# A change to a kernel

A Trainium2 kernel in Tile for eight cores. Each change is traced through the code before it is run; then its result is given, and at the end why.

## The inputs

From the reference program:

~~~python
D_MODEL = 2048
BATCH = 1
SEQ = 1024
DEPTH = 1
CHUNK = 64
EPS = 1e-6
D_A = D_MODEL // 2
A_HEADS = 8
A_DK = D_A // A_HEADS
A_DV = D_A // A_HEADS
D_B = D_MODEL // 2
CONV_W = 3
N_BRANCH = 2
IN_SIZES = (D_A, D_A, D_A, D_A, D_B, D_B, D_B, D_B)
IN_COLS = sum(IN_SIZES)
kernel_name = "hgrn2_shortconv_gated_hybrid"
_drawn_inputs = setup_float32
def setup_float32(seed: int = 0) -> dict:
    key = jax.random.key(0)
    ks = jax.random.split(key, 16)
    f32 = jnp.float32
    nrm = lambda k, shape, scale: (jax.random.normal(k, shape, f32) * scale)
    return {
        "x": nrm(ks[0], (BATCH, SEQ, D_MODEL), 1.0),
        "c": nrm(ks[1], (BATCH, D_MODEL), 1.0),
        "w_ada": nrm(ks[2], (DEPTH, D_MODEL, 3 * D_MODEL), D_MODEL ** -0.5),
        "b_ada": nrm(ks[3], (DEPTH, 3 * D_MODEL), 0.02),
        "g_pre": 1.0 + nrm(ks[4], (DEPTH, D_MODEL), 0.02),
        "w_in": nrm(ks[5], (DEPTH, D_MODEL, IN_COLS), D_MODEL ** -0.5),
        "lb_logits": nrm(ks[6], (DEPTH + 1, D_A), 0.1),
        "g_head_a": 1.0 + nrm(ks[7], (DEPTH, A_DV), 0.02),
        "conv_w": nrm(ks[8], (DEPTH, CONV_W, D_B), CONV_W ** -0.5),
        "conv_b": nrm(ks[9], (DEPTH, D_B), 0.02),
        "w_up_a": nrm(ks[10], (DEPTH, D_A, D_MODEL), D_A ** -0.5),
        "w_up_b": nrm(ks[11], (DEPTH, D_B, D_MODEL), D_B ** -0.5),
        "w_merge": nrm(ks[12], (DEPTH, D_MODEL, N_BRANCH * D_MODEL), D_MODEL ** -0.5),
        "b_merge": nrm(ks[13], (DEPTH, N_BRANCH * D_MODEL), 0.02),
        "w_o": nrm(ks[14], (DEPTH, D_MODEL, D_MODEL), D_MODEL ** -0.5),
        "g_post": 1.0 + nrm(ks[15], (DEPTH, D_MODEL), 0.02),
    }
def setup_float32(seed=0):
    import zlib
    import numpy as np
    out = dict(_drawn_inputs(seed))
    spreads = {}
    factors = {'g_pre': 3.018,
     'lb_logits': 3.998,
     'g_head_a': 64.0,
     'conv_b': 37.842,
     'b_merge': 8.0,
     'g_post': 14.766}
    for name, (base, spread) in spreads.items():
        noise = np.random.default_rng([zlib.crc32(name.encode()), seed]).standard_normal(out[name].shape)
        drawn = base * np.exp(spread * noise) if base else spread * noise
        out[name] = __import__('jax').numpy.asarray(drawn.astype(out[name].dtype))
    for name, factor in factors.items():
        out[name] = (out[name] * factor).astype(out[name].dtype)
    return out
def setup_inputs():
    return {k: jnp.asarray(v).astype(jnp.bfloat16) for k, v in setup_float32(0).items()}
~~~

## The kernel

This version passes the check below.

~~~python
from concourse import mybir
import concourse.bass as bass
from concourse.libnrt import ArmIdentity, get_fabric
from concourse.masks import make_identity
BF = mybir.dt.bfloat16
F32 = mybir.dt.float32
U16 = mybir.dt.uint16
A = mybir.AluOpType
AF = mybir.ActivationFunctionType
G = [list(range(8))]
EPS = 1e-6
D = 2048
KT = 16
def input_shard_spec():
    ax = ("core_a", "core_b", "hbm")
    return {
        "w_up_a": (None, None, ax),
        "w_up_b": (None, None, ax),
        "g_head_a": (None, None),
    }
def kernel(tc, ins, outs):
    nc = tc.nc
    out = outs[0]
    x = ins["x"][0]
    w_ada = ins["w_ada"][0]
    w_in = ins["w_in"][0]
    w_merge = ins["w_merge"][0]
    w_o = ins["w_o"][0]
    pid = nc.sync.partition_id()
    with tc.sbuf_pool(name="sb", bufs=1) as sb, tc.sbuf_pool(name="wk", bufs=1) as wk, \
            tc.psum_pool(name="ps", bufs=1) as pp:
        def slot(i, shape, name, dt=BF):
            return sb.tile(shape, dt, name=name, tag=f"t{i}")
        def big(name, shape=None, dt=F32):
            return pp.tile(shape or [128, 512], dt, name=name, tag="big", bufs=4)
        def tr(name, shape, dt):
            return pp.tile(shape, dt, name=name, tag="tr", bufs=2)
        def sc(name, shape, dt=F32):
            return pp.tile(shape, dt, name=name, tag="sc", bufs=1)
        def ob(name, shape, dt=F32):
            return pp.tile(shape, dt, name=name, tag="ob", bufs=1)
        nosync = mybir.DependencyInfo(mybir.DependencyClass.NoSync, mybir.DependencyReason.DATA)
        sync = mybir.DependencyInfo(mybir.DependencyClass.Sync, mybir.DependencyReason.DATA)
        last = {}
        def keep(key, one):
            if key in last:
                tc.add_manual_dep(one.ins, last[key].ins.name, nosync, reason="issue order")
            last[key] = one
            return one
        def ld(out, in_):
            return keep("ld", nc.sync.dma_start(out=out, in_=in_))
        def ln_exp_tables():
            tc.add_manual_dep(nc.scalar.preload_act_table_set("natural_log_exp_and_others").ins, last["act"].ins.name, nosync,
                              reason="table order")
        def act(*a, **k):
            return keep("act", nc.scalar.activation(*a, **k))
        last["act"] = nc.scalar.preload_act_table_set("natural_log_exp_and_others")
        vec = sb.tile([16, 128], BF, name="vec")
        vecb = sb.tile([16, 128], BF, name="vecb")
        vecc = sb.tile([4, 128], BF, name="vecc")
        xr = [slot(12, [128, D], "xr0"), slot(13, [128, D], "xr1"), slot(14, [128, 512], "xr2"), slot(18, [128, D], "xr3")]
        nc.scalar.dma_start(out=vec[:, :], in_=ins["c"][0].rearrange("(r p) -> r p", p=128))
        for i in range(2):
            ld(xr[i][:], x[128 * i:128 * i + 128, :])
        ld(vecb[:, :], ins["g_pre"][0].rearrange("(r p) -> r p", p=128))
        ada = [slot(j, [128, 4, 512], f"ada{j}") for j in range(3)]
        ada += [slot(3, [128, 2, 512], "ada3"), slot(7, [128, 2, 512], "ada4")]
        ada_v = w_ada.rearrange("(k p) e -> p k e", p=128)
        ld(ada[0][:], ada_v[:, 0:4, bass.ds(pid * 512, 512)])
        ld(vecc[:, :], ins["b_ada"][0][bass.ds(pid * 512, 512)].rearrange("(r p) -> r p", p=128))
        for t, k in ((ada[1], 4), (ada[2], 8), (ada[3], 12), (ada[4], 14)):
            ld(t[:], ada_v[:, k:k + t.shape[1], bass.ds(pid * 512, 512)])
        def ada_k(k):
            return ada[k // 4][:, k % 4, :] if k < 12 else ada[k // 2 - 3][:, k % 2, :]
        for g in range(4):
            ld(xr[2][32 * g:32 * g + 32, :], x[256:512, 512 * g:512 * g + 512][bass.ds(pid * 32, 32), :])
        wm = [slot(8 + j, [128, 4, 2, 256], f"wm{j}") for j in range(4)]
        wm_v = w_merge.rearrange("(k p) (b e) -> p k b e", p=128, b=2)
        def after(load, event):
            tc.add_manual_dep(load.ins, event.ins.name, sync, reason="the exchange takes the DMA engines first")
            return load
        def load_wm(j, b):
            return ld(wm[j][:, :, b, :], wm_v[:, 4 * j:4 * j + 4, b, bass.ds(pid * 256, 256)])
        for j in range(2):
            load_wm(j, 0)
        ident = sb.tile([128, 128], BF, name="ident")
        make_identity(nc, ident[:])
        ones = sb.tile([128, 128], BF, name="ones")
        nc.gpsimd.memset(ones[:], 1.0)
        onef = wk.tile([128, 128], F32, name="onef", tag="b")
        nc.gpsimd.memset(onef[:], 1.0)
        eps = sb.tile([128, 1], F32, name="eps")
        nc.vector.memset(eps[:], EPS)
        pm = sb.tile([128, 128], F32, name="pm")
        nc.gpsimd.memset(pm[:], 0.0)
        for s in (-96, -64, -32, 0, 32, 64, 96):
            nc.gpsimd.affine_select(out=pm[:], in_=pm[:], compare_op=A.not_equal, fill=1.0, base=s,
                                    pattern=[[-1, 128]], channel_multiplier=1)
        pmb = sb.tile([128, 128], BF, name="pmb")
        nc.gpsimd.tensor_copy(pmb[:], pm[:])
        def dv(one):
            return keep("dve", one)
        vps = sc("vps", [128, 16], BF)
        nc.tensor.transpose(vps[:], vec[:], ident[0:16, 0:16])
        Vc = sb.tile([128, 16], F32, name="Vc")
        dv(nc.vector.tensor_copy(Vc[:], vps[:]))
        ce = sb.tile([128, 16], F32, name="ce")
        act(ce[:], Vc[:], AF.Exp, scale=-1.0)
        cd = sb.tile([128, 16], F32, name="cd")
        dv(nc.vector.tensor_scalar(cd[:], ce[:], 1.0, None, A.add))
        cr = sb.tile([128, 16], F32, name="cr")
        dv(nc.vector.reciprocal(cr[:], cd[:]))
        cs = sb.tile([128, 16, 2], BF, name="cs")
        dv(nc.vector.tensor_tensor(cs[:, :, 0], cr[:], Vc[:], A.mult))
        c2 = sb.tile([128, 16], F32, name="c2")
        dv(nc.vector.tensor_tensor(c2[:], cr[:], Vc[:], A.mult))
        dv(nc.vector.tensor_tensor(cs[:, :, 1], c2[:], cs[:, :, 0], A.subtract))
        xT = [big(f"xT{j}", [128, 4, 256], BF) for j in range(4)]
        for i in range(2):
            for k in range(KT):
                nc.tensor.transpose(xT[k // 4][:, k % 4, 128 * i:128 * i + 128], xr[i][:, 128 * k:128 * k + 128], ident[:])
        vpb = tr("vpb", [128, 16], BF)
        nc.tensor.transpose(vpb[:], vecb[:], ident[0:16, 0:16])
        V = sb.tile([128, 16], F32, name="V")
        nc.scalar.copy(V[:], vpb[:])
        facs = sb.tile([128, 32], F32, name="facs")
        nc.gpsimd.memset(facs[:, 0:16], 1.0)
        nc.gpsimd.tensor_copy(facs[:, 16:32], V[:])
        offs = sb.tile([128, 8], F32, name="offs")
        nc.gpsimd.memset(offs[:, 0:4], 0.0)
        nc.gpsimd.memset(offs[:, 4:8], 1.0)
        fac = sb.tile([128, 4], F32, name="fac")
        pool_pid = nc.gpsimd.partition_id()
        nc.gpsimd.tensor_copy(fac[:], facs[:, bass.ds(pool_pid * 4, 4)])
        off = sb.tile([128, 1], F32, name="off")
        nc.gpsimd.tensor_copy(off[:], offs[:, bass.ds(pool_pid, 1)])
        mps = ob("mps", [128, 4])
        def mps_part(lo, hi):
            for k in range(lo, hi):
                for c in range(4):
                    for p in range(2):
                        one = nc.tensor.matmul(mps[:, c:c + 1], ada_k(k)[:, 128 * c:128 * c + 128], cs[:, k, p:p + 1],
                                               start=(k == 0 and c == 0 and p == 0), stop=False, skip_group_check=True)
                        if k == lo and c == 0 and p == 0 and lo:
                            pe(one)
                if k == 0:
                    for c in range(4):
                        nc.tensor.matmul(mps[:, c:c + 1], vecc[:], ident[0:4, c:c + 1], start=False, stop=False,
                                         skip_group_check=True)
            return one
        one = mps_part(0, 1)
        last["pe"] = one
        dg = wk.tile([128, 4, 128], F32, name="dg", tag="lf")
        rps = sc("rps", [128, 449])
        Rt = wk.tile([128, 448], F32, name="Rt", tag="th")
        xR = sb.tile([128, KT, 256], F32, name="xR", tag="ys1")
        ss = [sb.tile([128, 1], F32, name=f"xss{i}") for i in range(4)]
        COL = [0, 128, 256, 384]
        ROWS = [128, 128, 128, 64]
        junks = [slot((15, 16, 17, 16)[i], [128, 512 if i == 2 else D], f"junk{i}") for i in range(4)]
        def sq(i):
            rows = ROWS[i]
            junk = junks[i]
            if i != 1:
                act(junk[0:rows, :], xr[i][0:rows, :], AF.Square, accum_out=ss[i][0:rows, :])
            else:
                dv(nc.vector.scalar_tensor_tensor(junk[0:rows, :], xr[i][0:rows, :], 1.0, xr[i][0:rows, :],
                                                  A.mult, A.mult, accum_out=ss[i][0:rows, :]))
        def rstd(i):
            rstd_a(i)
            rstd_b(i)
        xrs = {}
        def rstd_a(i):
            rows = ROWS[i]
            ln = sb.tile([128, 1], F32, name=f"xln{i}")
            total = ss[i]
            if i == 2:
                total = rps[:, 448:449]
                pe(nc.tensor.matmul(total, pm[:], ss[2][:], start=True, stop=True, skip_group_check=True))
            act(ln[0:rows, :], total[0:rows, :], AF.Ln, scale=1.0 / D, bias=eps[0:rows, :])
            rs = sb.tile([128, 1], F32, name=f"xrs{i}")
            act(rs[0:rows, :], ln[0:rows, :], AF.Exp, scale=-0.5)
            xrs[i] = rs
        def rstd_b(i):
            rstd_dg(i)
            rstd_mm(i)
        dgb = [wk.tile([128, 2, 128], BF, name=f"dgb{i}") for i in range(2)]
        def rstd_dg(i):
            rows, rs = ROWS[i], xrs[i]
            eye = ident[0:rows, 0:rows]
            if i < 2:
                dv(nc.vector.tensor_scalar(dg[0:rows, i, 0:rows], eye, rs[0:rows, 0:1], None, A.mult))
            else:
                hi, lo = (dgb[i - 2][0:rows, j, 0:rows] for j in range(2))
                dv(nc.vector.tensor_scalar(hi, eye, rs[0:rows, 0:1], None, A.mult))
                dv(nc.vector.scalar_tensor_tensor(lo, eye, rs[0:rows, 0:1], hi, A.mult, A.subtract))
        def rstd_mm(i):
            rows = ROWS[i]
            o = rps[:, COL[i]:COL[i] + rows]
            if i < 2:
                pe(nc.tensor.matmul(o, onef[0:rows, :], dg[0:rows, i, 0:rows], start=True, stop=True, skip_group_check=True))
            else:
                for j in range(2):
                    pe(nc.tensor.matmul(o, ones[0:rows, :], dgb[i - 2][0:rows, j, 0:rows], start=(j == 0), stop=(j == 1),
                                        skip_group_check=True))
        def pe(one):
            return keep("pe", one)
        xTo = [tr("xToA", [128, 4, 128], BF), tr("xToB", [128, KT, 64], BF)]
        xRo = [sb.tile([128, KT, 32], F32, name="xRoA", tag="ys0"), slot(15, [128, KT, 64], "xRoB", F32)]
        def own_t(i):
            rows = ROWS[2 + i]
            for k in range(4 if i == 0 else KT):
                pe(nc.tensor.transpose(xTo[i][:, k, :], xr[2 + i][0:rows, 128 * k:128 * k + 128], ident[0:rows, 0:rows]))
        def own_r(i):
            lo, rows = COL[2 + i], ROWS[2 + i]
            dv(nc.vector.tensor_copy(Rt[:, lo:lo + rows], rps[:, lo:lo + rows]))
            if i == 0:
                dv(nc.vector.tensor_tensor(xRo[0][:].rearrange("p (g j) t -> p g j t", g=4),
                                           xTo[0][:].rearrange("p j (g t) -> p g j t", g=4),
                                           Rt[:, lo:lo + 128].rearrange("p (g t) -> p g t", g=4).unsqueeze(2)
                                           .to_broadcast([128, 4, 4, 32]), A.mult))
            else:
                dv(nc.vector.tensor_tensor(xRo[1][:], xTo[1][:],
                                           Rt[:, lo:lo + rows].unsqueeze(1).to_broadcast([128, KT, rows]), A.mult))
        sq(0)
        sq(1)
        rstd(0)
        rstd(1)
        dv(nc.vector.tensor_copy(Rt[:, 0:256], rps[:, 0:256]))
        def xr_part(j):
            dv(nc.vector.tensor_tensor(xR[:, 4 * j:4 * j + 4, :], xT[j][:],
                                       Rt[:, 0:256].unsqueeze(1).to_broadcast([128, 4, 256]), A.mult))
        xs = slot(16, [128, 4, 256], "xs")
        keep("act", nc.scalar.copy(xs[:], xT[3][:]))
        nc.gpsimd.tensor_tensor(xR[:, 12:16, :], xs[:], Rt[:, 0:256].unsqueeze(1).to_broadcast([128, 4, 256]), A.mult)
        for j in range(2):
            xr_part(j)
        one = mps_part(1, KT)
        pe(one)
        mymod = sb.tile([128, 4], F32, name="mymod")
        mod_made = dv(nc.vector.scalar_tensor_tensor(mymod[:], mps[:], off[:, 0:1], fac[:], A.add, A.mult))
        xr_part(2)
        mod = sb.tile([128, 8, 4], F32, name="mod")
        with tc.collective(replica_groups=G, shared_outs=[mod[:]], sems=2) as mc:
            recv, sent = mc.sems
            inc = mc.remote_dma_broadcast_einops(mod[:], mymod[:], remote_sem=recv, repeat="R p f -> S p R f", local_sem=sent)
            mc.wait_inc(recv, inc, acquire=[mod[:]])
        after(load_wm(2, 0), mod_made)
        load_wm(3, 0)
        for j in range(4):
            load_wm(j, 1)
        warm = big("warm")
        def fill(n, w=512):
            for _ in range(n):
                pe(nc.tensor.matmul(warm[:, 0:w], ident[:], ada[2][:, 3, 0:w], start=True, stop=True))
        own_t(0)
        sq(2)
        fill(1, 384)
        rstd_a(2)
        fill(2)
        fill(1, 128)
        modf = mod[:].rearrange("p r f -> p (r f)")
        gs = modf[:, 16:32]
        hT = [sb.tile([128, 8, KT, 32], BF, name=f"hT{q}", tag=f"H{q}") for q in range(4)]
        h0v = hT[0][:].rearrange("p a b c -> p (a b c)").rearrange("p (k t) -> p k t", t=256)
        first = {(b, c): big(f"mps{b}{c}") for b in range(2) for c in range(2)}
        def merge_mm(ps, h, qq, b, ks):
            for k in ks:
                for c in range(2):
                    one = nc.tensor.matmul(ps[b, c][:, 256 * qq:256 * qq + 256], wm[k // 4][:, k % 4, b, 128 * c:128 * c + 128],
                                           hk(2 * h + qq, k), start=(k == 0), stop=(k == KT - 1))
            return one
        def hk(q, k):
            return h0v[:, k, :] if q == 0 else hT[q][:, :, k, :]
        for k in range(KT):
            if k in (1, 5, 8, 10):
                nc.gpsimd.tensor_scalar(h0v[:, k, :], xR[:, k, :], gs[:, k:k + 1], modf[:, k:k + 1], A.mult, A.add)
            elif k in (3, 6, 9, 11, 13):
                act(h0v[:, k, :], xR[:, k, :], AF.Identity, scale=gs[:, k:k + 1], bias=modf[:, k:k + 1])
            else:
                dv(nc.vector.tensor_scalar(h0v[:, k, :], xR[:, k, :], gs[:, k:k + 1], modf[:, k:k + 1], A.mult, A.add))
            if k == 2:
                rstd_dg(2)
                last["pe"] = pe(merge_mm(first, 0, 0, 0, range(0, 3)))
                rstd_mm(2)
            if k == 7:
                own_r(0)
        hown = sb.tile([128, 3, KT, 32], BF, name="hown", tag="xres")
        ht = wk.tile([128, KT, 32], F32, name="ht", tag="bm")
        for eng, lo, hi in ((nc.gpsimd, 8, KT), (nc.vector, 0, 8)):
            ks = slice(lo, hi)
            ht1 = eng.tensor_tensor(ht[:, ks], xRo[0][:, ks], gs[:, ks].unsqueeze(2).to_broadcast([128, hi - lo, 32]), A.mult)
            h_made = eng.tensor_tensor(hown[:, 0, ks], ht[:, ks], modf[:, lo:hi].unsqueeze(2).to_broadcast([128, hi - lo, 32]),
                                       A.add)
            if eng is nc.vector:
                dv(ht1)
                dv(h_made)
        mc.wait_inc(sent, nc.gpsimd.remote_dma_broadcast_local_sem_inc, acquire_for_writing=[mymod[:]], block_collective=True)
        def own_rows():
            own_t(1)
            rstd_mm(3)
            own_r(1)
        def own_h():
            for k in range(KT):
                o, i = hown[:, 1:3, k, :], xRo[1][:, k, :].rearrange("p (q t) -> p q t", q=2)
                if k % 2:
                    act(o, i, AF.Identity, scale=gs[:, k:k + 1], bias=modf[:, k:k + 1])
                else:
                    dv(nc.vector.tensor_scalar(o, i, gs[:, k:k + 1], modf[:, k:k + 1], A.mult, A.add))
        def send_h(qs):
            with tc.collective(replica_groups=G, shared_outs=[hT[q][:] for q in qs], sems=1) as cc:
                (recv,) = cc.sems
                inc = 0
                for q in qs:
                    inc += cc.remote_dma_broadcast_einops(hT[q][:], hown[:, q - 1], remote_sem=recv,
                                                          repeat="R p k t -> S p R k t")
                cc.wait_inc(recv, inc, acquire=[hT[q][:] for q in qs])
        send_h((1,))
        cmask = sb.tile([128, 4, 128], BF, name="cmask")
        nc.gpsimd.memset(cmask[:], 1.0)
        nc.gpsimd.affine_select(out=cmask[:], in_=cmask[:], compare_op=A.is_ge, fill=0.0, base=0,
                                pattern=[[0, 4], [1, 128]], channel_multiplier=-1)
        nc.gpsimd.memset(cmask[0:64, :, 64:128], 0.0)
        smask = sb.tile([128, 512], BF, name="smask")
        nc.gpsimd.memset(smask[:], 1.0)
        nc.gpsimd.memset(smask[:].rearrange("p (c t) -> p c t", t=64)[:, :, 0:1], 0.0)
        at = sb.tile([128, 4, 128], BF, name="at")
        kz = sb.tile([128, 4, 2, 128], BF, name="kz")
        nc.gpsimd.memset(at[:], 0.0)
        nc.gpsimd.memset(kz[:], 0.0)
        u = sb.tile([128, 2 + 1024], BF, name="u")
        nc.gpsimd.memset(u[:, 0:2], 0.0)
        SEG = [1, 2, 5, 6, 0, 3, 4, 7]
        w_in_v = w_in.rearrange("(k p) e -> p k e", p=128)
        win = {}
        def load_win(n):
            s = SEG[n]
            win[s] = slot((n + 4) % 8, [128, KT, 128], f"win{s}")
            for j in range(2):
                ks = slice(8 * j, 8 * j + 8)
                ld(win[s][:, ks], w_in_v[:, ks, bass.ds(pid * 128 + s * 1024, 128)])
        for q in range(2):
            one = ld(xr[3][32 * q:32 * q + 32, :], x[256 * (q + 2):256 * (q + 3), :][bass.ds(pid * 32, 32), :])
            if q == 0:
                after(one, h_made)
        vec2 = sb.tile([11, 128], BF, name="vec2")
        ld(vec2[0:2, :], ins["lb_logits"][:, bass.ds(pid * 128, 128)])
        ld(vec2[2:3, :], ins["g_head_a"][:, :])
        ld(vec2[3:6, :], ins["conv_w"][0][:, bass.ds(pid * 128, 128)])
        ld(vec2[6:7, :], ins["conv_b"][:, bass.ds(pid * 128, 128)])
        bm_src = ins["b_merge"][0].rearrange("(b c) -> b c", b=2)
        for b in range(2):
            ld(vec2[7 + 2 * b:9 + 2 * b, :], bm_src[b][bass.ds(pid * 256, 256)].rearrange("(r p) -> r p", p=128))
        for n in range(8):
            load_win(n)
        wg = [slot(18 + j, [128, 8, 256], f"wg{j}") for j in range(2)]
        for j in range(2):
            ld(wg[j][:], ada_v[:, 8 * j:8 * j + 8, bass.ds(pid * 256 + 4096, 256)])
        wu = [slot(12, [128, 8, 256], "wua"), slot(13, [128, 8, 256], "wub")]
        for b, nm in enumerate(("w_up_a", "w_up_b")):
            ld(wu[b][:], ins[nm][0].rearrange("(k p) e -> p k e", p=128))
        bg = sb.tile([128, 256], BF, name="bg")
        ld(bg[:], ins["b_ada"][:, bass.ds(pid * 256 + 4096, 256)].to_broadcast([128, 256]))
        gpo = sb.tile([128, 256], BF, name="gpo")
        ld(gpo[:], ins["g_post"][:, bass.ds(pid * 256, 256)].to_broadcast([128, 256]))
        xres = sb.tile([128, 4, 512], BF, name="xres", tag="xres")
        xq = x.rearrange("(q r) c -> r q c", q=4)
        for g in range(4):
            ld(xres[32 * g:32 * g + 32, :, :], xq[bass.ds(pid * 32, 32), :, 512 * g:512 * g + 512])
        wo_slots = [14, 16, 17, 19, 15, 18, 4, 5, 6, 7, 0, 1, 2, 3, 8, 9]
        wo = []
        def load_wo(lo, hi):
            for k in range(lo, hi):
                t = slot(wo_slots[k], [128, D], f"wo{k}")
                ld(t[:], w_o[128 * k:128 * k + 128, :])
                wo.append(t)
        ys = [sb.tile([128, 8, 2, 512], BF, name=f"ys{h}", tag=f"ys{h}") for h in range(2)]
        Sst = [sb.tile([128, 128], F32, name=f"S{i}") for i in range(2)]
        def proj(h, s, name):
            ps = big(f"{name}{h}")
            for qq in range(2):
                for k in range(KT):
                    nc.tensor.matmul(ps[:, 256 * qq:256 * qq + 256], win[s][:, k, :], hk(2 * h + qq, k),
                                     start=(k == 0), stop=(k == KT - 1))
            return ps
        def w5(name, dt=F32, tag=None):
            return wk.tile([128, 512], dt, name=name, tag=tag or name)
        def c3(ap):
            return ap.rearrange("p (c t) -> p c t", t=64)
        def merge(h, hooks={}):
            ps = {(b, c): big(f"mps{b}{c}") for b in range(2) for c in range(2)} if h else first
            for qq in range(2):
                for b in range(2):
                    one = merge_mm(ps, h, qq, b, range(0 if h or qq or b else 3, KT))
                    if (qq, b) in hooks:
                        hooks[qq, b](one)
                    if qq == 1:
                        for c in range(2):
                            t = wk.tile([128, 512], BF, name=f"mg{h}{b}{c}")
                            yield t, ps[b, c], b, c
        mg = {}
        def merge_tanh(h, t, ps, b, c):
            act(t[:], ps[:], AF.Tanh, scale=0.5, bias=bmh[:, 2 * b + c:2 * b + c + 1])
            mg[h, b, c] = t
        def half(h, hook=None):
            fps = proj(h, 1, "f")
            th = w5("th")
            act(th[:], fps[:], AF.Tanh, scale=0.5)
            ln_exp_tables()
            ips = proj(h, 2, "i")
            if hook is not None:
                hook()
            lf = w5("lf")
            act(lf[:], th[:], AF.Ln, scale=h1[:, 0:1], bias=h2[:, 0:1])
            iT = w5("iT", BF)
            nc.scalar.copy(iT[:], ips[:])
            b = w5("b")
            nc.vector.tensor_tensor_scan(b[:], smask[:], lf[:], 0.0, A.mult, A.add)
            kk = w5("kk")
            nc.vector.tensor_scalar(kk[:], th[:], nh1[:, 0:1], h1[:, 0:1], A.mult, A.add)
            bm = w5("bm")
            nc.vector.tensor_tensor(c3(bm[:]), c3(b[:]), c3(b[:])[:, :, 31:32].to_broadcast([128, 8, 64]), A.subtract)
            bl = w5("bl")
            nc.vector.tensor_tensor(c3(bl[:]), c3(b[:])[:, :, 63:64].to_broadcast([128, 8, 64]), c3(b[:]), A.subtract)
            E4 = bl
            act(E4[:], bl[:], AF.Exp)
            E2 = w5("E2", tag="lf")
            act(E2[:], bm[:], AF.Exp, scale=-1.0)
            E1 = bm
            act(E1[:], bm[:], AF.Exp)
            E3 = b
            act(E3[:], b[:], AF.Exp)
            ko = w5("ko", BF)
            nc.vector.tensor_tensor(ko[:], kk[:], E4[:], A.mult)
            kr = w5("kr", BF)
            nc.vector.tensor_tensor(kr[:], kk[:], E2[:], A.mult)
            cps = proj(h, 5, "cc")
            cc_ = w5("cc_", tag="cv")
            nc.scalar.copy(cc_[:], cps[:])
            vt = tr("vt", [128, 4, 128], BF)
            for p in range(4):
                nc.tensor.transpose(vt[:, p, :], iT[:, 128 * p:128 * p + 128], ident[:])
            v = wk.tile([128, 4, 128], BF, name="v")
            nc.vector.tensor_copy(v[:], vt[:])
            vbp = proj(h, 6, "vb")
            o0 = 2 + 512 * h
            nc.vector.tensor_tensor(u[:, o0:o0 + 512], vbp[:], cc_[:], A.mult)
            kt_ = tr("kt_", [128, 4, 128], BF)
            for p in range(4):
                nc.tensor.transpose(kt_[:, p, :], ko[:, 128 * p:128 * p + 128], ident[:])
            nc.vector.tensor_copy(kz[0:64, :, 0, :], kt_[0:64])
            nc.vector.tensor_copy(kz[64:128, :, 1, :], kt_[64:128])
            cv = w5("cv")
            nc.scalar.activation(cv[:], u[:, o0:o0 + 512], AF.Identity, scale=cw[:, 2:3], bias=cw[:, 3:4])
            cv1 = cv
            nc.vector.scalar_tensor_tensor(cv1[:], u[:, o0 - 1:o0 + 511], cw[:, 1:2], cv[:], A.mult, A.add)
            cv2 = cv
            nc.vector.scalar_tensor_tensor(cv2[:], u[:, o0 - 2:o0 + 510], cw[:, 0:1], cv1[:], A.mult, A.add)
            qps = proj(h, 0, "q")
            qr = w5("qr", BF)
            nc.vector.tensor_tensor(qr[:], qps[:], E1[:], A.mult)
            qi = w5("qi", BF)
            nc.vector.tensor_tensor(qi[:], qps[:], E3[:], A.mult)
            Sb = wk.tile([128, 8, 128], BF, name="Sb")
            if h == 0:
                nc.vector.memset(Sst[0][:], 0.0)
            for g2 in range(2):
                ds = tr(f"ds{g2}", [128, 4, 128], F32)
                for c in range(4):
                    p = 2 * g2 + c // 2
                    nc.tensor.matmul(ds[:, c, :], kz[:, p, c % 2, :], v[:, p, :], start=True, stop=True)
                for c in range(4):
                    n = 4 * g2 + c
                    cur, nxt = Sst[n % 2], Sst[(n + 1) % 2]
                    if not (h == 0 and n == 0):
                        nc.scalar.copy(Sb[:, n, :], cur[:])
                    nc.vector.scalar_tensor_tensor(nxt[:], cur[:], E3[:, 64 * n + 63:64 * n + 64], ds[:, c, :], A.mult, A.add)
            zps = proj(h, 3, "z")
            tz = w5("tz")
            act(tz[:], zps[:], AF.Tanh, scale=0.5)
            zs = tz
            nc.vector.scalar_tensor_tensor(zs[:], tz[:], 1.0, zps[:], A.add, A.mult)
            scp = sc("scp", [128, 4, 128])
            for p in range(4):
                nc.tensor.matmul(scp[:, p, :], kr[:, 128 * p:128 * p + 128], qr[:, 128 * p:128 * p + 128], start=True, stop=True)
            nc.vector.copy_predicated(at[:], cmask[:].bitcast(U16), scp[:])
            bps = proj(h, 4, "bb")
            cb = cv2
            nc.vector.tensor_tensor(cb[:], bps[:], cv2[:], A.mult)
            op = ob("op", [128, 512])
            for p in range(4):
                first = h == 0 and p == 0
                nc.tensor.matmul(op[:, 128 * p:128 * p + 128], v[:, p, :], at[:, p, :], start=True, stop=False,
                                 skip_group_check=True)
                for e in range(2):
                    n = 2 * p + e
                    if first and e == 0:
                        continue
                    nc.tensor.matmul(op[:, 64 * n:64 * n + 64], Sb[:, n, :], qi[:, 64 * n:64 * n + 64], start=False,
                                     stop=True, skip_group_check=True)
            o2 = w5("o2", BF, tag="iT")
            nc.scalar.activation(o2[:], op[:], AF.Square)
            zbp = proj(h, 7, "zb")
            y = wk.tile([128, 2, 512], BF, name="y")
            tzb = w5("tzb")
            act(tzb[:], zbp[:], AF.Tanh, scale=0.5)
            ssp = sc("ssp", [128, 512])
            nc.tensor.matmul(ssp[:], ones[:], o2[:], start=True, stop=True)
            ln_exp_tables()
            ln = w5("rs")
            act(ln[:], ssp[:], AF.Ln, scale=1.0 / 128, bias=eps[:, 0:1])
            zbs = tzb
            nc.vector.scalar_tensor_tensor(zbs[:], tzb[:], 1.0, zbp[:], A.add, A.mult)
            rs = ln
            act(rs[:], ln[:], AF.Exp, scale=-0.5)
            nc.vector.tensor_tensor(y[:, 1, :], cb[:], zbs[:], A.mult)
            on = rs
            nc.vector.scalar_tensor_tensor(on[:], op[:], gh[:, 0:1], rs[:], A.mult, A.mult)
            nc.vector.tensor_tensor(y[:, 0, :], on[:], zs[:], A.mult)
            with tc.collective(replica_groups=G, shared_outs=[ys[h][:]], sems=1) as cc:
                (recv,) = cc.sems
                inc = cc.remote_dma_broadcast_einops(ys[h][:], y[:], remote_sem=recv, repeat="R p b t -> S p R b t")
                cc.wait_inc(recv, inc, acquire=[ys[h][:]])
        V2 = sb.tile([128, 11], F32, name="V2")
        bmh = sb.tile([128, 4], F32, name="bmh")
        def channel_vectors(mm):
            last["pe"] = mm
            vps2 = ob("vps2", [128, 11], BF)
            pe(nc.tensor.transpose(vps2[:], vec2[:], ident[0:11, 0:11]))
            rstd_dg(3)
            dv(nc.vector.tensor_copy(V2[:], vps2[:]))
            dv(nc.vector.tensor_scalar(bmh[:], V2[:, 7:11], 0.5, None, A.mult))
            own_rows()
        for i, one in enumerate(merge(0, {(0, 1): lambda mm: (sq(3), rstd_a(3)), (1, 0): channel_vectors})):
            merge_tanh(0, *one)
            if i == 1:
                own_h()
                send_h((2, 3))
        lbd = sb.tile([128, 1], F32, name="lbd")
        dv(nc.vector.tensor_tensor(lbd[:], V2[:, 0:1], V2[:, 1:2], A.subtract))
        lbt = sb.tile([128, 1], F32, name="lbt")
        act(lbt[:], lbd[:], AF.Tanh, scale=0.5)
        h1 = sb.tile([128, 1], F32, name="h1")
        dv(nc.vector.tensor_scalar(h1[:], lbt[:], -0.25, 0.25, A.mult, A.add))
        nh1 = sb.tile([128, 1], F32, name="nh1")
        dv(nc.vector.tensor_scalar(nh1[:], lbt[:], 0.25, -0.25, A.mult, A.add))
        h2 = sb.tile([128, 1], F32, name="h2")
        dv(nc.vector.tensor_scalar(h2[:], lbt[:], 0.25, 0.75, A.mult, A.add))
        gh = sb.tile([128, 1], F32, name="gh")
        dv(nc.vector.tensor_scalar(gh[:], V2[:, 2:3], 0.5, None, A.mult))
        cw = sb.tile([128, 4], F32, name="cw")
        dv(nc.vector.tensor_scalar(cw[:], V2[:, 3:7], 0.5, None, A.mult))
        half(0)
        csb = wk.tile([128, KT, 32], BF, name="csb", tag="qr")
        nc.vector.tensor_copy(csb[:], cs[:, :, 0:1].to_broadcast([128, KT, 32]))
        gps = big("gps", [128, 256])
        for k in range(KT):
            g = k % 4
            nc.tensor.matmul(gps[32 * g:32 * g + 32, :], csb[:, k, :], wg[k // 8][:, k % 8, :], start=(k < 4), stop=(k >= 12),
                             tile_position=(0, 32 * g))
        ghi = wk.tile([128, 256], BF, name="ghi", tag="kk")
        nc.scalar.copy(ghi[:], gps[:])
        glo = wk.tile([128, 256], BF, name="glo", tag="qi")
        nc.vector.tensor_tensor(glo[:], gps[:], ghi[:], A.subtract)
        gp = sb.tile([128, 512], BF, name="gp")
        def gate2():
            gpt = big("gpt", [128, 256])
            nc.tensor.matmul(gpt[:], pmb[:], ghi[:], start=True, stop=False)
            nc.tensor.matmul(gpt[:], pmb[:], glo[:], start=False, stop=True)
            ga = wk.tile([128, 256], F32, name="ga", tag="tz")
            nc.vector.tensor_tensor(ga[:], gpt[:], bg[:], A.add)
            gb = wk.tile([128, 256], BF, name="gb", tag="tzb")
            nc.vector.scalar_tensor_tensor(gb[:], ga[:], 0.5, gpo[:], A.mult, A.mult)
            gall = slot(18, [128, 8, 256], "gall")
            with tc.collective(replica_groups=G, shared_outs=[gall[:]], sems=1) as cc:
                (recv,) = cc.sems
                inc = cc.remote_dma_broadcast_einops(gall[:], gb[:], remote_sem=recv, repeat="R p f -> S p R f")
                cc.wait_inc(recv, inc, acquire=[gall[:]])
            gallf = gall[:].rearrange("p r f -> p (r f)")
            for g in range(4):
                nc.vector.tensor_copy(gp[32 * g:32 * g + 32, :], gallf[32 * g:32 * g + 32, 512 * g:512 * g + 512])
        load_wo(0, 5)
        half(1, gate2)
        load_wo(5, 14)
        for one in merge(1):
            merge_tanh(1, *one)
        load_wo(14, 16)
        rr = [sb.tile([128, 8, 2, 32], BF, name=f"rr{q}") for q in range(4)]
        for h in range(2):
            for qq in range(2):
                q = 2 * h + qq
                mt = wk.tile([128, 8, 2, 32], BF, name="mt", tag=("qr", "qi", "y", "Sb")[q])
                for c in range(2):
                    part = []
                    for b in range(2):
                        ps = big("ups", [128, 256])
                        for k in range(8):
                            nc.tensor.matmul(ps[:], wu[b][:, k, 128 * c:128 * c + 128], ys[h][:, k, b, 256 * qq:256 * qq + 256],
                                             start=(k == 0), stop=(k == 7))
                        t = wk.tile([128, 256], F32, name=f"pp{b}", tag=("kk", "bl")[b])
                        nc.vector.scalar_tensor_tensor(t[:], mg[h, b, c][:, 256 * qq:256 * qq + 256], 1.0, ps[:], A.add, A.mult)
                        part.append(t)
                    nc.vector.tensor_tensor(mt[:, :, c, :], part[0][:].rearrange("p (s t) -> p s t", t=32),
                                            part[1][:].rearrange("p (s t) -> p s t", t=32), A.add)
                with tc.collective(replica_groups=G, shared_outs=[rr[q][:]], sems=1) as cc:
                    (recv,) = cc.sems
                    inc = cc.remote_dma_broadcast_einops(rr[q][:], mt[:], remote_sem=recv, rearrange="R p S c t -> S p R c t")
                    cc.wait_inc(recv, inc, acquire=[rr[q][:]])
        ln_exp_tables()
        place = {ArmIdentity(k, n=128).logical: ArmIdentity(k, n=128).pa for k in range(128)}
        fabric = get_fabric()
        def twin(i):
            return pieces[i][3] < 512 and pieces[i][2] == 0
        def to_first():
            for arm in tc.SwitchCoreId([mybir.EngineType.Pool, mybir.EngineType.SP], n=128):
                rank = arm.logical % 8
                first = place[arm.logical - rank]
                def mask(pa_):
                    return fabric.get_dma_mask(pa_.rid, int(pa_.se_id), first.rid, int(first.se_id))
                def engines(pa_):
                    return bin(mask(pa_)).count("1")
                if rank == 0:
                    cc.wait_entry_barrier(synchronizes=[])
                for i, (rv, q, lo, n) in enumerate(pieces):
                    if rank != 0:
                        cc.remote_dma(rv[:, rank, :], rv[:, 0, :], remote_sem=cc.sems[i], pid=first.pnc,
                                      routing_id=first.rid, dma_engine_mask=mask(arm.pa),
                                      local_sem=cc.sems[6] if twin(i) else None)
                    else:
                        cc.wait_inc(cc.sems[i], sum(engines(place[arm.logical + r]) for r in range(1, 8)),
                                    acquire=[rv[:, 1:8, :]])
                        for g in range(4):
                            cols = slice(512 * g + lo, 512 * g + lo + n)
                            nc.sync.dma_start(out=out[0, 256 * q:256 * q + 256, cols].rearrange("(r t) c -> t r c", t=32),
                                              in_=rv[32 * g:32 * g + 32, :, :])
                if rank != 0:
                    firsts = [p[0][:, 0, :] for i, p in enumerate(pieces) if twin(i)]
                    cc.wait_inc(cc.sems[6], len(firsts) * engines(arm.pa), acquire_for_writing=firsts, block_collective=True)
        def wproj(q, ps, lo, hi, c0, n):
            for k in range(lo, hi):
                for g in range(4):
                    one = nc.tensor.matmul(ps[32 * g:32 * g + 32, :], rr[q][:, k // 2, k % 2, :],
                                           wo[k][:, 512 * g + c0:512 * g + c0 + n],
                                           start=(k == 0), stop=(k == KT - 1), tile_position=(0, 32 * g))
                    if k == lo and g == 0:
                        keep("w", one)
            last["w"] = one
            return one
        def fv(one):
            return keep("fin", one)
        def gather(q, pg, ps, c0):
            n = ps.shape[-1]
            jk = wk.tile([128, n], BF, name="jk", tag="iT")
            ss = wk.tile([128, 1], F32, name="oss", tag=f"oss{c0}")
            act(jk[:], ps[:], AF.Square, accum_out=ss[:])
            sums = [(pm, ss)]
            if q < 3:
                hi = wk.tile([128, 1], BF, name="osh")
                fv(nc.vector.tensor_copy(hi[:], ss[:]))
                lo = wk.tile([128, 1], BF, name="osl")
                fv(nc.vector.tensor_tensor(lo[:], ss[:], hi[:], A.subtract))
                sums = [(pmb, hi), (pmb, lo)]
            fv(nc.vector.tensor_tensor(pg[:, c0:c0 + n], ps[:], gp[:, c0:c0 + n], A.mult))
            return sums
        def total(parts):
            tot = sc("tot", [128, 1])
            for i, (ones_, ss) in enumerate(parts):
                keep("w", nc.tensor.matmul(tot[:], ones_[:], ss[:], start=(i == 0), stop=(i == len(parts) - 1)))
            return tot
        def finish(q, pg, tot):
            ln = wk.tile([128, 1], F32, name="oln")
            act(ln[:], tot[:], AF.Ln, scale=0.25 / D, bias=eps[:, 0:1])
            rs = wk.tile([128, 1], F32, name="ors")
            act(rs[:], ln[:], AF.Exp, scale=-0.5)
            for rv, of, lo, n in pieces:
                if of == q:
                    fv(nc.vector.scalar_tensor_tensor(rv[:, 0, :], pg[:, lo:lo + n], rs[:, 0:1], xres[:, q, lo:lo + n],
                                                      A.mult, A.add))
        rvs = [sb.tile([128, 8, 512 if i < 2 else 256], BF, name=f"rv{i}", tag=("H0", "H1", "H2", "H3", "ys0", "ys1")[i])
               for i in range(6)]
        pieces = [(rvs[0], 0, 0, 512), (rvs[1], 1, 0, 512)]
        pieces += [(rvs[2 + i], 2 + i // 2, 256 * (i % 2), 256) for i in range(4)]
        with tc.collective(replica_groups=G, shared_outs=[rv[:] for rv in rvs], sems=7) as cc:
            held = None
            for q in range(4):
                pg = w5("pg", tag=("th", "lf")[q % 2])
                parts = []
                for c0, n in ((0, 512),) if q < 3 else ((0, 384), (384, 128)):
                    cut = 6 if q < 3 else 8
                    ps = big("wps", [128, n])
                    if held is not None and c0 == 0:
                        wproj(q, ps, 0, cut, c0, n)
                        tot = total(held[2])
                        wproj(q, ps, cut, KT, c0, n)
                        finish(*held[:2], tot)
                    else:
                        wproj(q, ps, 0, KT, c0, n)
                    parts += gather(q, pg, ps, c0)
                held = (q, pg, parts)
            finish(*held[:2], total(parts))
            to_first()
~~~

## The check

Each version is built for the chip and then run in the instruction-level simulator with its race detector on. The run must end, and the outputs must be finite and agree with the reference within bounds. A version can fail by a data race, a semaphore race, a deadlock, NaN or inf, wrong values, a read of memory that it has not written, or a refusal by the build. The simulator fills memory that was never written with NaN and refuses most reads of bytes that still belong to an earlier tile. Tile gives a tile its slot at its first write; tiles of one tag take their slots in the order in which the code first writes them, while other ready work may be reordered; a deadlock over slots is found when the kernel is built.

## Change 1, to the kernel above

~~~diff
--- before.py
+++ after.py
@@ -383,6 +383,13 @@
                     nc.tensor.matmul(ps[:, 256 * qq:256 * qq + 256], win[s][:, k, :], hk(2 * h + qq, k),
                                      start=(k == 0), stop=(k == KT - 1))
             return ps
+        def tokens(h, p, k):
+            q, j = 2 * h + p // 2, p % 2
+            return h0v[:, k, 128 * j:128 * j + 128] if q == 0 else hx[q][:, k, 128 * j:128 * j + 128]
+        hx = {}
+        def relayout(q):
+            hx[q] = sb.tile([128, KT, 256], BF, name=f"hx{q}", tag=f"hx{q % 2}")
+            nc.gpsimd.tensor_copy(hx[q][:].rearrange("p k (r t) -> p r k t", t=32), hT[q][:])
         def w5(name, dt=F32, tag=None):
             return wk.tile([128, 512], dt, name=name, tag=tag or name)
         def c3(ap):
@@ -407,13 +414,17 @@
             th = w5("th")
             act(th[:], fps[:], AF.Tanh, scale=0.5)
             ln_exp_tables()
-            ips = proj(h, 2, "i")
+            ips = big(f"i{h}")
+            for p in range(4):
+                for k in range(KT):
+                    nc.tensor.matmul(ips[:, 128 * p:128 * p + 128], tokens(h, p, k), win[2][:, k, :],
+                                     start=(k == 0), stop=(k == KT - 1))
             if hook is not None:
                 hook()
             lf = w5("lf")
             act(lf[:], th[:], AF.Ln, scale=h1[:, 0:1], bias=h2[:, 0:1])
-            iT = w5("iT", BF)
-            nc.scalar.copy(iT[:], ips[:])
+            v = wk.tile([128, 4, 128], BF, name="v")
+            nc.scalar.copy(v[:].rearrange("p a b -> p (a b)"), ips[:])
             b = w5("b")
             nc.vector.tensor_tensor_scan(b[:], smask[:], lf[:], 0.0, A.mult, A.add)
             kk = w5("kk")
@@ -437,11 +448,6 @@
             cps = proj(h, 5, "cc")
             cc_ = w5("cc_", tag="cv")
             nc.scalar.copy(cc_[:], cps[:])
-            vt = tr("vt", [128, 4, 128], BF)
-            for p in range(4):
-                nc.tensor.transpose(vt[:, p, :], iT[:, 128 * p:128 * p + 128], ident[:])
-            v = wk.tile([128, 4, 128], BF, name="v")
-            nc.vector.tensor_copy(v[:], vt[:])
             vbp = proj(h, 6, "vb")
             o0 = 2 + 512 * h
             nc.vector.tensor_tensor(u[:, o0:o0 + 512], vbp[:], cc_[:], A.mult)
@@ -531,11 +537,14 @@
             dv(nc.vector.tensor_copy(V2[:], vps2[:]))
             dv(nc.vector.tensor_scalar(bmh[:], V2[:, 7:11], 0.5, None, A.mult))
             own_rows()
+        relayout(1)
         for i, one in enumerate(merge(0, {(0, 1): lambda mm: (sq(3), rstd_a(3)), (1, 0): channel_vectors})):
             merge_tanh(0, *one)
             if i == 1:
                 own_h()
                 send_h((2, 3))
+        relayout(2)
+        relayout(3)
         lbd = sb.tile([128, 1], F32, name="lbd")
         dv(nc.vector.tensor_tensor(lbd[:], V2[:, 0:1], V2[:, 1:2], A.subtract))
         lbt = sb.tile([128, 1], F32, name="lbt")
~~~

### Trace

1. The diff, hunk by hunk.
 - Hunk 1 adds `tokens`, the dict `hx`, and `relayout(q)`. The latter makes `hx[q]`, `[128, KT, 256]` BF in pool `sb`, tags `hx0` and `hx1`, filled by a GpSimd copy from `hT[q]`.
 - Hunk 2 replaces `proj(h, 2, "i")` by 64 matmuls per half into `big(f"i{h}")`, with h as stationary operand and `win[2]` moving. `iT` goes, and `v` is written from PSUM by a ScalarE copy.
 - Hunk 3 removes the `vt` PSUM tile, its four transposes and the old `v` copy.
 - Hunk 4 calls `relayout(1)` before merge 0, then `relayout(2)` and `relayout(3)` after it.

2. Hunk 1, indices. `h0v` is `hT[0]` flattened to `(k t)` with t = 256, that is 16 x 256 = 4096 elements, equal to 8 x 16 x 32.
 - For h=0: p=0 gives q=0, j=0, columns 0:128; p=1 gives q=0, columns 128:256; p=2 gives q=1, j=0; p=3 gives q=1, j=1.
 - For h=1: p=0 gives q=2, p=3 gives q=3, j=1.
 - So `hx[1]`, `hx[2]` and `hx[3]` are needed and all three are made.
 - The destination view `"p k (r t) -> p r k t"` is `[128, 8, 16, 32]`, the shape of `hT[q]`. Column 32r+t of `hx[q][:, k]` receives `hT[q][:, r, k, t]`, the order that `hk` gives `proj`. Values agree.

3. Is the copy legal for GpSimd? Source and destination are both SBUF bf16, partitions come from dim 0 unchanged, and later dims step within the row (256, then 1, under a step of 32). Nothing touches PSUM. The operands are legal.

4. Hunk 1, space. Growth is not small: one `hx` tile is 16 x 256 x 2 = 8192 bytes per partition. `f"hx{q % 2}"` gives `hx1` for q=1 and 3, and `hx0` for q=2. Neither tag occurs in the old code, so no existing slot is shared, and the pools have bufs=1. Two new slots make 16384 bytes. All sizes can be formed, so the total is added up, with small tiles rounded up to 32 bytes.
 - Tags `t0` to `t19`: the largest tile of each is 4096 (`win`, `wm`, `wu`, `wo`, `gall`), so 20 x 4096 = 81920.
 - `vec`, `vecb`, `vecc`: 768, reaching 82688.
 - `ident`, `ones`, `eps`, `pm`, `pmb`: 256+256+32+512+256 = 1312, reaching 84000.
 - `Vc`, `ce`, `cd`, `cr`, `cs`, `c2`, `V`: 448. `facs` 128; `offs`, `fac`, `off` 96. Reaching 84672.
 - `ys0` and `ys1`: 8 x 2 x 512 x 2 = 16384 each, reaching 117440.
 - `xss`, `xln`, `xrs`: twelve at 32 = 384; `mymod` 32, `mod` 128. Reaching 117984.
 - `H0` to `H3`: 8192 each, reaching 150752.
 - `xres` (with `hown`): 4096, reaching 154848.
 - `cmask`, `smask`, `at`: 3072; `kz` 2048; `u` 2080. Reaching 162048.
 - `vec2` 256, `bg` 512, `gpo` 512, two `Sst` 1024: reaching 164352.
 - `V2` 64, `bmh` 32, six scalars 192, `cw` 32: reaching 164672.
 - `gp` 1024, four `rr` 4096: reaching 169792.
 - In `wk`: tags `b`, `lf`, `th`, `bm` 8192, `dgb0` and `dgb1` 1024: reaching 179008.
 - `iT` 1024, `kk` 2048, `bl` 2048, `ko` 1024, `kr` 1024, `cv` 2048, `v` 1024: reaching 189248.
 - `qr`, `qi` 2048, `Sb`, `tz`, `y`, `tzb`, `rs` 10240: reaching 201536.
 - Eight `mg` tiles at 1024: 8192, reaching 209728.
 - Two `oss`, `osh`, `osl`, `oln`, `ors`: 192, reaching 209920.

5. Against the limit: the Trainium skill, page "SBUF — State Buffer", gives 224 KiB active per partition and about 208 KiB usable once 16 KiB of DMA-descriptor scratch is reserved, which is 212992 bytes. The old kernel's 209920 fits with 3072 to spare. The new total is 209920 + 16384 = 226304, about 13 KiB over.

6. Does the diff give any space back? Removing the tile `iT` does not remove tag `iT`: `o2 = w5("o2", BF, tag="iT")` and `jk` still use it. `v` keeps its tag and size. `vt` was PSUM. So nothing in SBUF is freed. Could the rounding of small tiles explain 13 KiB? With no rounding at all the saving is well under 1 KiB, so the excess remains.
 Could the 16 KiB scratch be unreserved? Then 229376 would hold 226304. The kernel issues DMAs from SP and ACT, and the collectives run through Pool, but no printed line alters the carveout, and the old total sitting just below 208 KiB agrees with the limit. The excess stands.

7. Hunk 2, matmul. The stationary operand is `[128, 128]`: contraction over model channels, output partitions are tokens. The moving operand is `win[2][:, k, :]`, 128 columns. Output `ips[:, 128p:128p+128]` is tokens by channels, which is exactly what `vt[:, p, :]` held. One tile is 512 x 4 = 2048 bytes, one bank.
 For p=1, k=0, `start` clears the bank's written-bits. Group p=0 ended with k=15 before it in program order, and the PSUM page states that only bits and not data are cleared, so columns 0:128 survive. The same holds at p=3. Closed.

8. Who writes `v` before its readers? `nc.scalar.copy(v[:]..., ips[:])` writes all 512 bf16 columns, reading PSUM, both legal for ScalarE. The `ds` and `op` matmuls read it later under the same name. In half 1 the new `v` needs half 0's `v` released; its last readers are half 0's `op` matmuls, which depend on nothing in half 1. No read of old bytes follows.

9. Hunk 3, removed block. The `tr` tag loses one tile per half; `kt_`, `ds0` and `ds1` remain with two slots. No semaphore or wait goes with the removed lines.

10. Hunk 4, ordering. `relayout(1)` reads `hT[1]`, whose remote write is acquired by `cc.wait_inc(recv, inc, acquire=[...])` in `send_h((1,))`, already traced. `relayout(2)` and `relayout(3)` follow `send_h((2, 3))`.
 Tag `hx1` has one slot: `hx[3]` is first written only after `hx[1]` is released by half 0's `i` matmuls, which stand later in the code. Is that a cycle? Those matmuls need `hx[1]`, `h0v`, `win[2]` and a `big` slot, none made by `relayout(3)`. Half 0's Pool work, the `ys` send, comes after them; other ready work may pass. `wg[0]` in `t18` likewise stands before `sq(3)`'s reads of `xr[3]`. No cycle appears.

11. Weighing. Layout, matmul orientation, accumulation flags, acquisition and slot order close. The space sum does not: two new 8 KiB tags carry 205 KiB to 221 KiB against 208 KiB usable. Allocation is settled at build, before any instruction runs, and on every schedule. The forecast is a refusal by the build for lack of SBUF space; the residual doubt is whether the whole reserve is withheld from the pools.

Verdict before the run: the build refuses it (chance of passing: 8 in 100).

### Result

The version was refused by the build.

~~~text
ValueError: Not enough space for pool "wk" with 39.1875 kb per partition, max_allocated=0 in MemoryType.SB. There was 26.03125 kb per partition left
Pool allocated at kernel.py:36
~~~

## Trying a fix

Step 5 found it: tags `hx0` and `hx1` add 16384 bytes, so pool "wk" needs 39.1875 kb per partition and 26.03125 kb was left. The repair must reuse space: `ys1` lies idle between `xR` and `ys[1]`, provided `relayout(3)` follows half 0's reads of `hx[1]`.

~~~diff
--- before.py
+++ after.py
@@ -386,9 +386,8 @@
         def tokens(h, p, k):
             q, j = 2 * h + p // 2, p % 2
-            return h0v[:, k, 128 * j:128 * j + 128] if q == 0 else hx[q][:, k, 128 * j:128 * j + 128]
-        hx = {}
+            return h0v[:, k, 128 * j:128 * j + 128] if q == 0 else hx[:, q % 2, k, 128 * j:128 * j + 128]
+        hx = sb.tile([128, 2, KT, 256], BF, name="hx", tag="ys1")
         def relayout(q):
-            hx[q] = sb.tile([128, KT, 256], BF, name=f"hx{q}", tag=f"hx{q % 2}")
-            nc.gpsimd.tensor_copy(hx[q][:].rearrange("p k (r t) -> p r k t", t=32), hT[q][:])
+            nc.gpsimd.tensor_copy(hx[:, q % 2].rearrange("p k (r t) -> p r k t", t=32), hT[q][:])
         def w5(name, dt=F32, tag=None):
             return wk.tile([128, 512], dt, name=name, tag=tag or name)
@@ -545,5 +544,4 @@
                 send_h((2, 3))
         relayout(2)
-        relayout(3)
         lbd = sb.tile([128, 1], F32, name="lbd")
         dv(nc.vector.tensor_tensor(lbd[:], V2[:, 0:1], V2[:, 1:2], A.subtract))
@@ -560,5 +558,5 @@
         cw = sb.tile([128, 4], F32, name="cw")
         dv(nc.vector.tensor_scalar(cw[:], V2[:, 3:7], 0.5, None, A.mult))
-        half(0)
+        half(0, lambda: relayout(3))
         csb = wk.tile([128, KT, 32], BF, name="csb", tag="qr")
         nc.vector.tensor_copy(csb[:], cs[:, :, 0:1].to_broadcast([128, KT, 32]))
~~~

The shared tile is 2 x 16 x 256 x 2 = 16384 bytes, exactly the size of `ys1`, so the total returns to that of the passing kernel. First writes on the tag run `xR`, `hx`, `ys[1]`, `rvs[5]`. The hook runs after half 0's `i` matmuls, so the third copy cannot replace values they still need. The remaining risk is a fault in the new matmuls or Pool copies that the refused build hid. Chance of passing: 85 in 100.

The patched version passed the check.

The pass confirms that the `hx` tile fits under `ys1`, and that the matmuls and Pool copies agree with the reference; it was not run on a chip. "so pool "wk" needs 39.1875 kb" is false: `wk` needs that without the change too, and the growth of `sb` lowers what is left. The patch cures the fault for the check. It gives up the early freeing of `ys1`: `ys[1]` now waits for half 1's `i` matmuls.

## Why change 1 failed

The rule is that the pools of a partition that are open at the same time must fit together in its usable SBUF. The build applies it, and the Trainium skill's SBUF page puts the limit near 208 KiB. Before the change nothing had to be shared for `hx`: without the two new tags 43040 bytes would be left for `wk`, which takes 40128, so the older kernel builds with 2912 bytes to spare.

On a chip. The build refuses this version, so no program exists and nothing reaches a chip.

The trace in hindsight. The forecast was right. Steps 4 to 6 decided it: step 4's figures for `wk`, 209920 − 169792 = 40128, equal the need that the message gives.

Step 5 is false in "3072 to spare": the message gives 2912. The excess is 13472 bytes, not the 13312 that its totals imply. The 160 bytes between them belong either to `sb` or to the limit; no printed line says which.

The result settles step 6's doubt: the pools do not get the 16 KiB reserve. Step 10's close, "No cycle appears", leaned on reordering of ready work and stays untested for the old tags: the build stopped at the pool, and the patched version issues `relayout(3)` after half 0's `i` matmuls instead. Its pass bears out the layout, matmul and `v` arguments of steps 2, 3, 7 and 8.

To carry over. When a change adds tags or larger tiles to a nearly full SBUF, sum every tag of the pools open at the same time at its largest tile times its number of slots, and compare with about 208 KiB per partition. A removed tile frees its tag's whole space only if no other tile uses the tag. Otherwise it frees, per slot, only the amount by which it exceeded the largest tile that remains.
